# A change to a kernel

A Trainium2 kernel in Tile. Each change is traced through the code before it is run; then its result is given, and at the end why.

## The inputs

From the reference program:

~~~python
D_MODEL = 1024
BATCH = 1
SEQ = 512
DEPTH = 1
SC_WIDTH = D_MODEL // 4
SC_GROUPS = 4
SC_KERNEL = 3
SB_HEAD_DIM = 64
SB_HEADS = (D_MODEL // 4) // SB_HEAD_DIM
SB_WIDTH = SB_HEADS * SB_HEAD_DIM
SB_BLOCK = 128
SSM_INNER = D_MODEL // 2
SSM_HEAD_DIM = 64
SSM_HEADS = SSM_INNER // SSM_HEAD_DIM
SSM_GROUPS = 2
SSM_STATE = 64
SSM_CONV = 4
SSM_CHUNK = 256
SSM_CONV_DIM = SSM_INNER + 2 * SSM_GROUPS * SSM_STATE
N_BRANCH = 3
FFN_HIDDEN = -(-8 * D_MODEL // (3 * 256)) * 256
NORM_EPS = 1e-6
N_MOD = 6
PROJ_SIZES = (SC_WIDTH, SC_WIDTH, SC_WIDTH,
              SB_WIDTH, SB_WIDTH, SB_WIDTH,
              SSM_INNER, SSM_CONV_DIM, SSM_HEADS,
              D_MODEL, D_MODEL, D_MODEL)
IN_PROJ = sum(PROJ_SIZES)
kernel_name = "hybrid_shortconv_stickbreak_ssd_block"
_drawn_inputs = setup_inputs
def setup_inputs(seed: int = 0) -> dict:
    key = jax.random.key(seed)
    ks = jax.random.split(key, 24)
    f32 = jnp.float32
    def nrm(k, shape, fan_in):
        return jax.random.normal(k, shape, f32) * (fan_in ** -0.5)
    def gain(k, shape):
        return 1.0 + 0.05 * jax.random.normal(k, shape, f32)
    dt0 = jnp.exp(jax.random.uniform(ks[14], (DEPTH, SSM_HEADS), f32,
                                     jnp.log(1e-3), jnp.log(1e-1)))
    return {
        "x": jax.random.normal(ks[0], (BATCH, SEQ, D_MODEL), f32),
        "c": jax.random.normal(ks[1], (BATCH, D_MODEL), f32),
        "mod_w": nrm(ks[2], (DEPTH, D_MODEL, N_MOD * D_MODEL), D_MODEL),
        "mod_b": 0.02 * jax.random.normal(ks[3], (DEPTH, N_MOD * D_MODEL), f32),
        "g_pre_mix": gain(ks[4], (DEPTH, D_MODEL)),
        "g_post_mix": gain(ks[5], (DEPTH, D_MODEL)),
        "g_pre_ffn": gain(ks[6], (DEPTH, D_MODEL)),
        "g_post_ffn": gain(ks[7], (DEPTH, D_MODEL)),
        "w_in": nrm(ks[8], (DEPTH, D_MODEL, IN_PROJ), D_MODEL),
        "sc_conv_w": nrm(ks[9], (DEPTH, SC_KERNEL, SC_WIDTH), SC_KERNEL),
        "ssm_conv_w": nrm(ks[10], (DEPTH, SSM_CONV, SSM_CONV_DIM), SSM_CONV),
        "ssm_conv_b": 0.02 * jax.random.normal(ks[11], (DEPTH, SSM_CONV_DIM), f32),
        "ssm_dt_bias": dt0 + jnp.log(-jnp.expm1(-dt0)),
        "ssm_a_log": jnp.log(jax.random.uniform(ks[12], (DEPTH, SSM_HEADS), f32, 1.0, 16.0)),
        "ssm_d": 1.0 + 0.1 * jax.random.normal(ks[13], (DEPTH, SSM_HEADS), f32),
        "ssm_norm_w": gain(ks[15], (DEPTH, SSM_INNER)),
        "w_sc_out": nrm(ks[16], (DEPTH, SC_WIDTH, D_MODEL), SC_WIDTH),
        "w_sb_out": nrm(ks[17], (DEPTH, SB_WIDTH, D_MODEL), SB_WIDTH),
        "w_ssm_out": nrm(ks[18], (DEPTH, SSM_INNER, D_MODEL), SSM_INNER),
        "w_o": nrm(ks[19], (DEPTH, D_MODEL, D_MODEL), D_MODEL),
        "w_ffn_in": nrm(ks[20], (DEPTH, D_MODEL, 2 * FFN_HIDDEN), D_MODEL),
        "w_ffn_out": nrm(ks[21], (DEPTH, FFN_HIDDEN, D_MODEL), FFN_HIDDEN),
    }
def setup_inputs(seed=0):
    import zlib
    import numpy as np
    out = dict(_drawn_inputs(seed))
    spreads = {}
    factors = {'ssm_conv_b': 8.0, 'ssm_d': 8.0, 'ssm_norm_w': 5.535}
    for name, (base, spread) in spreads.items():
        noise = np.random.default_rng([zlib.crc32(name.encode()), seed]).standard_normal(out[name].shape)
        drawn = base * np.exp(spread * noise) if base else spread * noise
        out[name] = __import__('jax').numpy.asarray(drawn.astype(out[name].dtype))
    for name, factor in factors.items():
        out[name] = (out[name] * factor).astype(out[name].dtype)
    return out
~~~

## The kernel

This version passes the check below. Parts that the changes do not touch are left out, as marked.

~~~python
from contextlib import ExitStack, nullcontext
import concourse.bass as bass
import concourse.tile as tile
from concourse import mybir
from concourse._compat import with_exitstack
F32 = mybir.dt.float32
FR = mybir.dt.float32r
AF = mybir.ActivationFunctionType
ALU = mybir.AluOpType
PSUM = bass.MemoryType.PSUM
P = 128
T = 512
NTB = T // P
D = 1024
KD = D // P
# ... lines 16 to 26 left out
def hybrid_block(ctx: ExitStack, tc, x, c, mod_w, mod_b, g_pre_mix, g_post_mix, g_pre_ffn,
# ... lines 28 to 31 left out
    vec, act, pool, pe = nc.vector, nc.scalar, nc.gpsimd, nc.tensor
# ... lines 33 to 36 left out
    cp = ctx.enter_context(tc.tile_pool(name="cp", bufs=1))
    wp = ctx.enter_context(tc.tile_pool(name="wp", bufs=4))
    sm = ctx.enter_context(tc.tile_pool(name="sm", bufs=2))
    gp = ctx.enter_context(tc.tile_pool(name="gp", bufs=1))
    ps = ctx.enter_context(tc.tile_pool(name="ps", bufs=8, space=PSUM))
    def bank(name):
        return ps.tile([P, 512], F32, tag="bank", name=name)
    def half(hf):
        return slice(hf * 512, hf * 512 + 512)
    def blk(tb):
        return slice(tb * P, (tb + 1) * P)
    act.preload_act_table_set("natural_log_exp_and_others")
    hh = gp.tile([P, KD, T], FR, tag="h_hi", name="hh")
    hl = gp.tile([P, KD, T], FR, tag="h_lo", name="hl")
    tq = ctx.enter_context(tc.tile_pool(name="tq", bufs=1, side="right"))
    def q2(name, dt=F32):
        return tq.tile([P, 512], dt, tag="q2", name=name, bufs=12)
    ma = ExitStack()
    tp = ma.enter_context(tc.tile_pool(name="tp", bufs=1))
    def t2(name, dt=F32):
        return tp.tile([P, 512], dt, tag="t2", name=name, bufs=NT2)
    c8 = cp.tile([P, KD], F32, name="c8")
    nc.scalar.dma_start(c8, c[0].rearrange("(p r) -> p r", r=KD))
    def raw_tile():
        return wp.tile([P, 2048], F32, tag="wraw", name="wraw", bufs=3)
# ... lines 62 to 70 left out
    def load_wx(k):
        wr = [t2("wxr")[:, 0:256], t2("wxr")[:, 0:384]]
# ... lines 73 to 76 left out
    xn = [[t2("xn") for _ in range(2)] for _ in range(NTB)]
    wrs = {}
    for tb in range(NTB):
        for hf in range(2):
            nc.sync.dma_start(xn[tb][hf], x[blk(tb), half(hf)])
# ... lines 82 to 92 left out
    def load_rows(eng, parts):
        for r0, src in parts:
            s2 = src.rearrange("a (r q) -> (a r) q", q=P)
            r0 = r0 + 32 if r0 >= 32 else r0
            eng.dma_start(rows[r0:r0 + s2.shape[0], :], s2)
# ... lines 98 to 104 left out
    pool.affine_select(out=ident, in_=ident, compare_op=ALU.not_equal, fill=1.0, base=0,
                       pattern=[[-1, P]], channel_multiplier=1)
    ones = cp.tile([P, P], F32, name="ones")
    pool.memset(ones, 1.0)
    onesr = cp.tile([P, P], FR, name="onesr")
    pool.memset(onesr.bitcast(F32), 1.0)
    dtb = cp.tile([P, 8], F32, name="dtb")
    aneg = cp.tile([P, 8], F32, name="aneg")
    dsk = cp.tile([P, 8], F32, name="dsk")
    def load_late():
        load_rows(nc.gpsimd, late)
        nc.gpsimd.dma_start(dtb, ssm_dt_bias[0].partition_broadcast(P))
        nc.gpsimd.dma_start(aneg, ssm_a_log[0].partition_broadcast(P))
        nc.gpsimd.dma_start(dsk, ssm_d[0].partition_broadcast(P))
# ... lines 119 to 127 stand in the diff
        pe.matmul(o, wlo, xhi, start=False, stop=stop)
    def sigm(dst, src):
        act.activation(dst, src, AF.Exp, scale=-1.0)
        act.activation(dst, dst, AF.Ln, bias=one_c)
        act.activation(dst, dst, AF.Exp, scale=-1.0)
    chunks, pieces, raws = [], [], []
    at = {"dma": 0, "split": 0, "use": 0, "raw": 0}
    def w_cols(src, c0, n=256):
        chunks.append(("cols", [[(0, KD, src[:, c0:c0 + n])]], n, n // P))
    def w_rows(src, k0, nk, fs, ncol):
        chunks.append(("rows", [[(0, nk, src[k0 * P:(k0 + nk) * P, fs])]], ncol,
                       nk * ncol // 1024))
    def load_chunk():
        kind, groups, ncol, npc = chunks[at["dma"]]
        at["dma"] += 1
        if kind == "wino":
            pieces.extend((kind, None, None, g) for g in groups)
            return
        got = []
        for parts in groups:
            raw = raw_tile()[:, 0:KD * 256 if kind != "cols" else KD * ncol]
            raw = raw.rearrange("p (k n) -> p k n", n=ncol)
            for k0, nk, src in parts:
                src = src if kind == "mod" else src.rearrange("(k p) n -> p k n", k=nk)
                nc.sync.dma_start(raw[:, k0:k0 + nk, :], src)
            got.append(raw)
        if kind == "mod":
            raws.append(got[0])
# ... lines 156 to 167 stand in the diff
        nk = {"cols": KD, "v": 2, "rows": 1024 // n}[kind]
        hi = wp.tile([P, 1024], FR, tag="whi", name="whi")[:, 0:nk * n]
        lo = wp.tile([P, 1024], FR, tag="wlo", name="wlo")[:, 0:nk * n]
        hi = hi.rearrange("p (k n) -> p k n", n=n)
        lo = lo.rearrange("p (k n) -> p k n", n=n)
        ks = slice(j * nk, (j + 1) * nk)
        if kind == "cols":
            split(hi, lo, raw[:, :, blk(j)])
        else:
            split(hi[:, :, 0:ncol], lo[:, :, 0:ncol], raw[:, ks, :])
        if kind == "v":
            split(hi[:, :, 256:264], lo[:, :, 256:264], wdr[:, ks, :])
        pieces[at["split"]] = (hi, lo)
        at["split"] += 1
    def split_to(n):
        while at["split"] < min(n, n_pieces):
            with tc.high_priority() if at["split"] < 5 else nullcontext():
                split_piece()
    def piece():
        i = at["use"]
        at["use"] += 1
# ... lines 189 to 200 stand in the diff
    def wino_src(u, i, g):
        c0 = g * FFN + (2 * u + i) * P
        return w_ffn_in[:, c0:c0 + P].rearrange("(k p) n -> p k n", k=8)
    def wino_load(u, i):
        if i and u in (1, 2):
            units[u][i] = []
            for a in range(2):
                raw = late_pool["fp"].tile([P, 2, T], F32, tag="f4", name="rawf", bufs=NU)
                for g in range(2):
                    nc.sync.dma_start(raw[:, g].rearrange("p (k n) -> p k n", k=4),
                                      wino_src(u, i, g)[:, 4 * a:4 * a + 4])
                units[u][i].append(raw)
            return
        if i and u % 2 or (u, i) == (0, 1):
            raw = late_pool["fp"].tile([P, 2048], F32, tag="raw4", name="wraw", bufs=1)
        else:
            raw = raw_tile()
        raw = raw.rearrange("p (g k n) -> p g k n", g=2, k=8)
        for g in range(2):
# ... lines 220 to 248 stand in the diff
        at["raw"] += 1
        while len(raws) <= i:
            load_chunk()
        return raws[i]
    V = cp.tile([P, 72], F32, name="V")
    b1p = cp.tile([P, KD], F32, name="b1p")
    sc8 = cp.tile([P, KD], F32, name="sc8")
    ss = sm.tile([P, NTB, 2], F32, name="ss1", bufs=1)
    rs = sm.tile([P, NTB], F32, name="rs1", bufs=1)
    px = {}
    def start_pre(k):
        mw2 = mws.pop(k).rearrange("p r j n -> p r (j n)")
        acc = t2("smacc").rearrange("p (a n) -> p a n", a=2)
        for r in range(2):
            act.activation(acc[:, r, :], mw2[:, r], AF.Copy, scale=sc8[:, r:r + 1])
        return mw2, acc
    def start_mod(k, pre=None):
        mw2, acc = pre or start_pre(k)
        for r in range(2, KD):
            vec.scalar_tensor_tensor(acc[:, r % 2, :], mw2[:, r], sc8[:, r:r + 1],
                                     acc[:, r % 2, :], op0=ALU.mult, op1=ALU.add)
        out_ = sm.tile([P, 256], F32, tag="macc", name="macc")
        vec.tensor_tensor(out_, acc[:, 0, :], acc[:, 1, :], ALU.add)
        return out_
    def start_col(k, acc):
# ... lines 274 to 277 left out
        vec.tensor_scalar(col[:, 0:1], pm[:, 0:1], V[:, R_MODB + k:R_MODB + k + 1], None,
                          op0=ALU.add)
        vec.tensor_scalar(col[:, 1:2], pm[:, 1:2], b1p[:, k:k + 1],
                          V[:, R_GMIX + k:R_GMIX + k + 1], op0=ALU.add, op1=ALU.mult)
# ... lines 282 to 287 left out
    def start_lo(k, h32, ts):
        vec.tensor_tensor(hl[:, k, ts], h32[:, ts], hh[:, k, ts].bitcast(F32), ALU.subtract)
    def start_w(k):
        wr = wrs.pop(k)
        wh = wp.tile([P, NX * P], FR, tag="whi", name="wxh")
        wl = wp.tile([P, NX * P], FR, tag="wlo", name="wxl")
        for r_, cs in zip(wr, (slice(0, 256), slice(256, 640))):
            act.copy(wh[:, cs], r_)
            pool.tensor_tensor(wl[:, cs], r_, wh[:, cs].bitcast(F32), ALU.subtract)
# ... lines 297 to 304 left out
    def squares(tb, eng2):
        act.activation(t2("sqx"), xn[tb][0], AF.Square, accum_out=ss[:, tb, 0:1])
        if eng2 is act:
            act.activation(t2("sqx"), xn[tb][1], AF.Square, accum_out=ss[:, tb, 1:2])
        else:
            vec.scalar_tensor_tensor(t2("sqx"), xn[tb][1], 1.0, xn[tb][1], op0=ALU.mult,
                                     op1=ALU.mult, accum_out=ss[:, tb, 1:2])
    def x_scale(t0):
        tr = slice(t0, t0 + 2)
        vec.tensor_tensor(rs[:, tr], ss[:, tr, 0], ss[:, tr, 1], ALU.add)
        rstd_from(rs[:, tr], rs[:, tr], D)
        for tb in (t0, t0 + 1):
# ... lines 317 to 319 left out
    with tc.manual_schedule(engines={ET.PE, ET.DVE, ET.Activation, ET.Pool}):
        act.activation(sc8, c8, AF.Exp, scale=-1.0)
        vec.tensor_scalar(sc8, sc8, 1.0, None, op0=ALU.add)
# ... lines 323 to 331 left out
        h32 = t2("h32")
        vec.tensor_copy(V[:, 0:24], pv[:, 0:24])
        vec.tensor_scalar(b1p, V[:, R_MODB + 8:R_MODB + 16], 1.0, None, op0=ALU.add)
# ... lines 335 to 357 left out
        for k in range(KD):
# ... lines 359 to 376 left out
            if more:
# ... lines 378 to 380 left out
                h32 = t2("h32")
# ... lines 382 to 408 left out
    tmpt = t2("tmpt")
# ... lines 410 to 414 left out
    for q in range(2):
        s_ = t2("sel32")
        s4 = s_.rearrange("p (h t) -> p h t", h=4)
# ... lines 418 to 425 left out
    def ssm_conv(m, src):
        xp = tp.tile([P, T + 3], F32, tag="xp", name="xp", bufs=2)
        pool.memset(xp[:, 0:3], 0.0)
        act.copy(xp[:, 3:], src)
        cv = t2("cv")
        def wcol(k):
            return V[:, R_SSM + 6 * k + m:R_SSM + 6 * k + m + 1]
        vec.tensor_scalar(cv, xp[:, 3:], wcol(3), V[:, R_CB + m:R_CB + m + 1], op0=ALU.mult,
                          op1=ALU.add)
        for k in (2, 1, 0):
            vec.scalar_tensor_tensor(cv, xp[:, k:k + T], wcol(k), cv, op0=ALU.mult, op1=ALU.add)
        sigm(xs[m], cv)
# ... lines 438 to 443 left out
    def w_mod(part, hf, rh):
        n0 = part * D + hf * 512
        src = mod_w[:, n0:n0 + 512].rearrange("(p r) n -> p r n", r=KD)
        chunks.append(("mod", [[(0, 4, src[:, 4 * rh:4 * rh + 4, :])]], 512, 0))
    def w_proj(mp):
        cs = slice(mp * 256, (mp + 1) * 256)
        chunks.append(("cols", [[(0, 2, w_sc_out[:, cs]), (2, 2, w_sb_out[:, cs]),
# ... lines 451 to 453 left out
    chunks.append(("v", [[(0, KD, w_in[:, C_V:C_V + 256])]], 256, 4))
# ... lines 455 to 467 left out
    for _ in range(2):
# ... lines 469 to 471 left out
    for hf in range(2):
        for k0 in range(0, MF, 4):
# ... lines 474 to 486 left out
        for tb in range(NTB):
# ... lines 488 to 490 left out
    for tb in range(NTB):
# ... lines 492 to 501 left out
    vec.tensor_scalar(r_, e_, 2.0, None, op0=ALU.add)
# ... lines 503 to 510 left out
    vec.scalar_tensor_tensor(pl, pl, 1.0, r_, op0=ALU.add, op1=ALU.mult)
    vec.tensor_scalar(dt, dt, 0.0, None, op0=ALU.max)
    vec.scalar_tensor_tensor(dt, pl, 2.0, dt, op0=ALU.mult, op1=ALU.add)
# ... lines 514 to 538 left out
    def attention():
# ... lines 540 to 547 left out
        def first(pr, cb, heads, st):
            n = T - cb * P
            w = max(n, 256)
            pz = bank("pz")
            for j, h in enumerate(heads):
                for q_ in (qhi, qlo):
                    pe.matmul(pz[:, j * w:(j + 1) * w], khl[h][:, blk(cb)], q_[h][:, T - w:],
                              start=(j == 0 and q_ is qhi), stop=False, skip_group_check=True)
            zv = view(pz, cb, w)[:, :, w - n:]
            et = t2("sb_e")
            ev = view(et, cb, n)
            with tc.high_priority():
                act.activation(ev, zv, AF.Abs)
                act.activation(ev, ev, AF.Exp, scale=-1.0)
                act.activation(ev, ev, AF.Ln, bias=one_c)
                vec.scalar_tensor_tensor(ev, zv, 0.0, ev, op0=ALU.max, op1=ALU.add)
                causal(ev)
                def parts():
                    sh, sl = view(t2("sb_hi", FR), cb, n), view(t2("sb_lo", FR), cb, n)
                    vec.tensor_copy(sh, ev)
                    vec.tensor_tensor(sl, ev, sh.bitcast(F32), ALU.subtract)
                    return sh, sl
                mine = parts()
            after = [st.get((cb + 1, h)) for h in heads]
            if cb == 3:
                for j, h in enumerate(heads):
                    st[cb, h] = (ev[:, j:j + 1], mine[0], mine[1], ev)
            elif cb:
                if cb == 2:
                    pool.tensor_tensor(ev[:, :, P:], ev[:, :, P:], after[0][3], ALU.add)
                else:
                    pool.tensor_tensor(ev[:, :, P:], ev[:, :, P:], after[0][0], ALU.add)
                sums = parts()
                for j, h in enumerate(heads):
                    st[cb, h] = (ev[:, j:j + 1], sums[0], sums[1], ev)
            return zv, mine, after
# ... lines 584 to 600 left out
        def third(pr, cb, heads, av_):
            avs = [av_[:, e, :] for e in range(av_.shape[1])]
            if len(heads) < 2:
                if heads[0] % 2 == 0:
                    held.append(avs[0])
                    return
                avs.insert(0, held.pop())
            if cb == 3:
                po[pr] = bank("po")
            for e in range(2):
                pe.matmul(po[pr][own[e], cb * P:], vblk(cb, 2 * pr + e), avs[e],
                          start=(cb == 3), stop=(cb == 0), skip_group_check=True)
            if cb == 0:
                act.copy(ybh[pr], po[pr])
                vec.tensor_tensor(ybl[pr], po[pr], ybh[pr].bitcast(F32), ALU.subtract)
        po, held, two, three = {}, [], None, None
        units = []
        for pr in range(2):
            a, b, st = 2 * pr, 2 * pr + 1, {}
            units += [(pr, 3, (a, b), st), (pr, 2, (a, b), st), (pr, 1, (a,), st),
                      (pr, 1, (b,), st), (pr, 0, (a,), st), (pr, 0, (b,), st)]
        for u in units + [None, None]:
            nxt = u and u[:3] + first(*u)
# ... lines 624 to 626 left out
            two = nxt
# ... lines 628 to 634 left out
    def ssd():
# ... lines 636 to 650 left out
        for tb in (1, 3):
# ... lines 652 to 654 left out
        for tb in range(NTB):
# ... lines 656 to 662 left out
            if tb % 2:
                yield
        ptb = bank("ptb")
        for tb in range(2):
            pe.transpose(ptb[:, tb * P:(tb + 1) * P], xs[4][:, tb * P:(tb + 1) * P], ident)
        btok = tp.tile([P, 2, P], F32, name="btok", bufs=1)
        act.copy(btok, ptb[:, 0:256].rearrange("p (a n) -> p a n", a=2))
        pr = bank("pr")
        for tb in range(NTB):
            pe.transpose(pr[0:8, tb * P:(tb + 1) * P], acs[:, tb, :], ident)
        acr = t2("acr", FR)
        pool.memset(acr.bitcast(F32), 0.0)
        vec.tensor_copy(acr[0:8, :], pr[0:8, :])
        vec.tensor_tensor(acr[32:40, :], pr[0:8, :], acr[0:8, :].bitcast(F32), ALU.subtract)
        wend = sm.tile([P, 2, 8], F32, name="wend")
        vec.tensor_tensor(wend, acs[:, 4:5, :].to_broadcast([P, 2, 8]), acs[:, 0:2, :],
                          ALU.subtract)
        act.activation(wend, wend, AF.Exp)
        xend = []
        for tb in range(2):
            xe = t2("xend")
            vec.tensor_tensor(v8(xe), xdt[tb],
                              wend[:, tb, :].unsqueeze(2).to_broadcast([P, 8, 64]), ALU.mult)
            xend.append(xe)
        yield
        cbm = []
        for g in range(2):
            bz = bzs[g]
            for ch in range(2):
                m_ = q2("cbm")
# ... lines 693 to 698 left out
                act.copy(m_[:, 0:384], pcb[:, 0:384])
# ... lines 700 to 703 left out
                cbm.append(m_)
        yield
# ... lines 706 to 710 left out
        prev = t2("prev")
        pool.memset(prev, 0.0)
        for g in range(2):
            gs = slice(g * 64, (g + 1) * 64)
            act.copy(prev[gs, g * 256:(g + 1) * 256], pst[gs, 0:256])
        prev = v8(prev)
        yield
        def decays(h):
# ... lines 719 to 721 left out
            ce = t2("ce")
            act.activation(ce[:, 0:256], pb[:, 256:512], AF.Exp)
            decs = []
            for ch in range(2):
                dec = t2("dec")
                for j in range(2):
                    tb = 2 * ch + j
                    n = 256 - j * P
                    vec.tensor_scalar(dec[:, j * 256:j * 256 + n], pb[:, tb * P:tb * P + n],
                                      acs[:, tb, h:h + 1], 0.0, op0=ALU.subtract, op1=ALU.min)
# ... lines 732 to 734 left out
                decs.append(dec)
            vec.tensor_tensor(ce[:, 0:256], ce[:, 0:256], xs[5][:, 256:512], ALU.mult)
            return decs, ce
        def apply(m, two):
            py = bank("py")
            for ch in range(2):
                for j in range(2):
                    tb = 2 * ch + j
                    n = 256 - j * P
                    for e, (decs, ce) in enumerate(two):
# ... lines 745 to 747 left out
            for e, (decs, ce) in enumerate(two):
                pe.matmul(py[own[e], 256:512], prev[:, 2 * m + e, :], ce[:, 0:256], start=False,
                          stop=True, skip_group_check=True)
            y = t2("ys")
            vec.scalar_tensor_tensor(y, xs[m], dcol[:, m:m + 1], py, op0=ALU.mult, op1=ALU.add)
            ys.append(y)
        queue = []
        for h in range(8):
            queue.append(decays(h))
            yield
            if len(queue) > 2:
                apply(h // 2 - 1, (queue.pop(0), queue.pop(0)))
        apply(3, queue)
        yield
        while len(zs) < 4:
            yield
        for g in range(2):
            sq = [t2("sqy") for _ in range(2)]
# ... lines 766 to 769 left out
            pool.tensor_tensor(sq[0], sq[0], sq[1], ALU.add)
            sh, sl = t2("sqh", FR), t2("sql", FR)
            split(sh, sl, sq[0])
            yield
# ... lines 774 to 776 left out
            rg = t2("rg")
            rstd_from(rg, pg, 256)
            for j in range(2):
# ... lines 780 to 782 left out
                split(ych[m], ycl[m], ys[m])
        yield
# ... lines 785 to 790 left out
    yah = [q2("yah", FR) for _ in range(2)]
    yal = [q2("yal", FR) for _ in range(2)]
    cvs = []
    for m in range(2):
        p1 = bank("pscc")
        cm_tile(p1, piece())
        cc = t2("cc")
        act.copy(cc, p1)
        cvs.append(cc)
    pump()
    for m in range(2):
# ... lines 802 to 804 left out
        up = tp.tile([P, T + 3], F32, tag="xp", name="up", bufs=2)
# ... lines 806 to 811 left out
        for k in (1, 0):
            vec.scalar_tensor_tensor(cv, up[:, k:k + T], wcol(k), cv, op0=ALU.mult, op1=ALU.add)
    for m in range(2):
# ... lines 815 to 818 left out
        split(yah[m], yal[m], cvs[m])
    for m in range(4):
        pz = bank("pzz")
        cm_tile(pz, piece())
        sg = t2("sgz")
        sigm(sg, pz)
        vec.tensor_tensor(sg, sg, pz, ALU.mult)
        zs.append(sg)
        pump()
    def gate():
# ... lines 829 to 831 left out
        gt = t2("gate")
        sigm(gt, pgt)
        return gt
    gts = [gate() for _ in range(6)]
    G1 = [t2("G1") for _ in range(2)]
    SH, SC = [], []
    rows_of = {2: (G1, g_post_mix, 0.0), 3: (SH, None, 0.0), 4: (SC, g_pre_ffn, 1.0)}
    def mods_in_turn(steps, rest, parts_):
        def row(part, hf, am):
            dsts, gain, plus = rows_of[part]
            dst = dsts[hf]
# ... lines 843 to 845 left out
            if gain is None:
                act.copy(dst, pm)
            else:
                vec.scalar_tensor_tensor(dst, pm, plus, dst, op0=ALU.add, op1=ALU.mult)
        last = None
        for part, hf in steps:
            if hf == 0 and part in (3, 4):
                rows_of[part][0].extend(q2("SHSC") for _ in range(2))
# ... lines 854 to 857 left out
                                    gain[0, hf * 512:hf * 512 + 512].partition_broadcast(P))
            acc = sm.tile([P, 512], F32, tag="macc2", name="macc2", bufs=1)
            for rh in range(2):
                mw = mod_chunk()
                for r in range(4):
                    c_ = sc8[:, 4 * rh + r:4 * rh + r + 1]
                    if rh + r == 0:
                        act.activation(acc, mw[:, r], AF.Copy, scale=c_)
                    else:
                        vec.scalar_tensor_tensor(acc, mw[:, r], c_, acc, op0=ALU.mult,
                                                 op1=ALU.add)
                if rh == 0:
                    yield
                    if last is not None:
# ... lines 872 to 877 stand in the diff
            if rest:
                yield
        yield
        row(*last)
    mh, ml, merged = [], [], []
    def split_merged():
        mh.append(t2("mh", FR))
        ml.append(t2("ml", FR))
        split(mh[-1], ml[-1], merged.pop(0))
    sides.append(mods_in_turn([(p_, hf) for p_ in (2, 3, 4) for hf in range(2)], True,
                              lambda: (t2("mah", FR), t2("mah", FR))))
    for mp in range(4):
        nxt = []
        if mp < 3:
            nxt = [gate() for _ in range(6)]
        else:
            while sides:
                pump()
        for j in range(2):
            m = 2 * mp + j
            hi, lo = piece()
            acc = None
            for b, (k0, nk, bh, bl) in enumerate(((0, 2, yah, yal), (2, 2, ybh, ybl),
                                                  (4, 4, ych, ycl))):
                pb = bank("pbr")
                for k in range(nk):
                    mm3(pb, hi[:, k0 + k, :], lo[:, k0 + k, :], bh[k], bl[k], k == 0,
# ... lines 905 to 909 left out
                elif m < 7:
                    nc.gpsimd.dma_start(acc, gt, accum_op=ALU.add)
                else:
                    vec.tensor_tensor(acc, acc, gt, ALU.add)
            if merged:
                split_merged()
            merged.append(acc)
            if m == 7:
                split_merged()
        gts = nxt
    hbh = gp.tile([P, 4, 4, 256], FR, tag="h_hi", name="hbh")
    hbl = gp.tile([P, 4, 4, 256], FR, tag="h_lo", name="hbl")
    x1 = gp.tile([P, NTB, D], F32, tag="x16", name="x1")
    for tb in range(NTB):
        nc.gpsimd.dma_start(x1[:, tb, :], x[blk(tb), :])
    def wo_mm(pos, tb, w, k):
        for hf in range(2):
            mm3(pos[hf], mh[k][:, blk(tb)], ml[k][:, blk(tb)], w[0][:, 0, half(hf)],
                w[1][:, 0, half(hf)], k == 0, k == KD - 1)
    sts, xms = {}, {}
    def chain_sq(tb, pos):
        st = sts[tb] = sm.tile([P, 6], F32, tag="st", name="st", bufs=4)
        for hf in range(2):
            act.activation(t2("sq2"), pos[hf], AF.Square, accum_out=st[:, hf:hf + 1])
    def chain_norm(tb, pos):
        st = sts[tb]
        vec.tensor_tensor(st[:, 0:1], st[:, 0:1], st[:, 1:2], ALU.add)
# ... lines 937 to 951 stand in the diff
        rstd_from(st[:, 5:6], st[:, 3:4], D)
    def chain_h2(tb):
        for hf in range(2):
            vec.scalar_tensor_tensor(xms[tb][hf], xms[tb][hf], sts[tb][:, 5:6], SH[hf],
                                     op0=ALU.mult, op1=ALU.add)
    def h2_tr(tb):
        pts = []
        for q in range(2):
            pt = bank("pt2")
            for j in range(4):
                pe.transpose(pt[:, blk(j)], xms[tb][q][:, blk(j)], ident)
            pts.append(pt.rearrange("p (k t) -> p k t", k=4))
        return pts
    raws2 = {}
    def h2_tiles(tb):
        for q, p3 in enumerate(h2_tr(tb)):
            split(hbh[:, q, :, blk(tb)], hbl[:, q, :, blk(tb)], p3)
            raws2[q, tb] = q2("braw").rearrange("p (k t) -> p k t", k=4)
            act.copy(raws2[q, tb], p3)
    def late_mm(tb):
        for k in range(KD - LATE, KD):
            wo_mm(pos[tb], tb, ws[k], k)
    todo = []
    for tp2 in range(2):
        tbs = (2 * tp2, 2 * tp2 + 1)
        pos = {tb: [bank("pwo") for _ in range(2)] for tb in tbs}
        ws = {}
        for k in range(KD - LATE):
            ws[k] = piece()
            for tb in tbs:
                wo_mm(pos[tb], tb, ws[k], k)
            if todo and k >= 2:
                h2_tiles(todo.pop(0))
        for k in range(KD - LATE, KD):
            ws[k] = piece()
        if tp2:
            break
        for tb in tbs:
            late_mm(tb)
# ... lines 991 to 996 stand in the diff
    def f4_tile(name, dt=F32):
        return fp.tile([P, 2, T], dt, tag="f4", name=name, bufs=NU)
    def temp(tag, n, bufs=1):
        return fx.tile([P, n], F32, tag=tag, name=tag, bufs=bufs)
    lo_t, hi_t = slice(0, 256), slice(256, 512)
    tb_of = {1: 0, 2: 1, 3: 2, 5: 3}
# ... lines 1003 to 1010 stand in the diff
        at["use"] += 1
        split_to(i + ahead)
        hi, lo = pieces[wino0 + WINO.index((u, q))]
        flush()
        for g in range(2):
            cs = slice(g * 256, g * 256 + 256)
            for k in range(4):
                if q in tb_of:
                    xh, xl = hbh[:, tb_of[q], k, :], hbl[:, tb_of[q], k, :]
                else:
                    xh, xl = (t_[k // 2][:, k % 2, :] for t_ in tx[q])
                for part, (a_, b_) in enumerate(((hi, xh), (hi, xl), (lo, xh))):
                    pe.matmul(o[:, cs], a_[:, g, k, :], b_,
# ... lines 1024 to 1037 stand in the diff
        c2 = two(temp("c2", 1024))
        vec.tensor_tensor(c2[:, 0, :], p7, u2, ALU.add)
# ... lines 1040 to 1049 stand in the diff
        fls.append([lo[:, m, :] for m in range(2)])
    def f_split(u):
        if u < 4:
            for parts_ in (fhs, fls):
                parts_.append([q2("fparts", FR) for _ in range(2)])
            for m in range(2):
                split(fhs[u][m], fls[u][m], f4s[u][:, m, :])
        else:
            f_parts(u, *[fo.tile([P, 2, T], FR, tag="f4o", name="fparts", bufs=4) if u < 6
                         else f4_tile("fparts", FR) for _ in range(2)])
    f4s, fhs, fls, pts = [], [], [], {}
# ... lines 1061 to 1200 stand in the diff
    def mah_late():
        t_ = wp.tile([P, 1024], FR, tag="whi", name="mah")
        return t_[:, 0:512], t_[:, 512:1024]
    so = sm.tile([P, NTB, 4], F32, name="so", bufs=1)
    y0 = gp.tile([P, NTB, 512], F32, tag="h_hi", name="y0")
    tt = gp.tile([P, 8, 512], F32, tag="h_lo", name="tt")
    G2 = [tt[:, 0, :], tt[:, 1, :]]
    rows_of[5] = (G2, g_post_ffn, 0.0)
    def fo_mm(o, tb, w, k0, cs):
        for k in range(2):
            mm3(o[:, cs], fhs[k0 // 2][k][:, blk(tb)], fls[k0 // 2][k][:, blk(tb)],
                w[0][:, k, cs], w[1][:, k, cs], k0 + k == 0, k0 + k == MF - 1)
    NPF = MF // 2
    for hf in range(2):
# ... lines 1215 to 1218 left out
        for i in range(NPF - LATE):
# ... lines 1220 to 1224 left out
            if hf == 0:
                if i == 0:
                    sides.append(mods_in_turn([(5, hf) for hf in range(2)], False, mah_late))
# ... lines 1228 to 1232 left out
        for tb, acc, cs in groups:
# ... lines 1234 to 1242 left out
            if cs.stop < 512:
                vec.tensor_tensor(so[:, tb, 0:1], so[:, tb, 0:1], so[:, tb, 1:2], ALU.add)
            if n == 1:
                vec.tensor_scalar(so[:, tb, 3:4], so[:, tb, 0:1], 1.0 / D, EPS, op0=ALU.mult,
                                  op1=ALU.add)
            if cs.stop < 512:
                continue
            xt = x1[:, tb, :]
# ... lines 1251 to 1254 left out
            def fin(eng, ys_, c0, n_):
                eng.scalar_tensor_tensor(xt[:, c0:c0 + n_], ys_, r, xt[:, c0:c0 + n_],
                                         op0=ALU.mult, op1=ALU.add)
# ... lines 1258 to 1265 left out
def kernel(**inputs):
# ... lines 1267 to 1270 left out
    arrays, args = {}, []
    for name in _INS:
        a = _np.ascontiguousarray(inputs[name])
        arrays[f"in_{name}_dram"] = a
        args.append(nc.dram_tensor(f"in_{name}_dram", a.shape, mybir.dt.from_np(a.dtype),
                                   kind="ExternalInput").ap())
    for i, (shape, dtype) in enumerate(_OUTS):
        args.append(nc.dram_tensor(f"out_{i}_dram", shape, mybir.dt.from_np(_np.dtype(dtype)),
                                   kind="ExternalOutput").ap())
    with tile.TileContext(nc) as tc:
        hybrid_block(tc, *args)
    r = _run(nc, [arrays], core_ids=[0])
    return r.results[0]["out_0_dram"]
~~~

## The check

Each version is built for the chip and then run in the instruction-level simulator with its race detector on. The run must end, and the outputs must be finite and agree with the reference within bounds. A version can fail by a data race, a semaphore race, a deadlock, NaN or inf, wrong values, a read of memory that it has not written, or a refusal by the build. The simulator fills memory that was never written with NaN and refuses most reads of bytes that still belong to an earlier tile. Tile gives a tile its slot at its first write; tiles of one tag take their slots in the order in which the code first writes them, while other ready work may be reordered; a deadlock over slots is found when the kernel is built.

## Change 1, to the kernel above

~~~diff
--- before.py
+++ after.py
@@ -119,9 +119,16 @@
     def rstd_from(dst, ssum, n):
         act.activation(dst, ssum, AF.Ln, scale=1.0 / n, bias=eps_c)
         act.activation(dst, dst, AF.Exp, scale=-0.5)
-    def split(hi, lo, src):
+    lows_ = []
+    def split(hi, lo, src, defer=False):
         act.copy(hi, src)
-        vec.tensor_tensor(lo, src, hi.bitcast(F32), ALU.subtract)
+        if defer:
+            lows_.append(lambda: vec.tensor_tensor(lo, src, hi.bitcast(F32), ALU.subtract))
+        else:
+            vec.tensor_tensor(lo, src, hi.bitcast(F32), ALU.subtract)
+    def lows():
+        while lows_:
+            lows_.pop(0)()
     def mm3(o, whi, wlo, xhi, xlo, start, stop):
         pe.matmul(o, whi, xhi, start=start, stop=False)
         pe.matmul(o, whi, xlo, start=False, stop=False)
@@ -156,12 +163,12 @@
         for j in range(npc):
             for raw in got:
                 pieces.append((kind, raw, ncol, j))
-    def split_piece():
+    def split_piece(defer=False):
         while at["split"] >= len(pieces):
             load_chunk()
         kind, raw, ncol, j = pieces[at["split"]]
         if kind == "wino":
-            pieces[at["split"]] = wino_piece(*j)
+            pieces[at["split"]] = wino_piece(*j, defer)
             at["split"] += 1
             return
         n = {"cols": P, "v": 264, "rows": ncol}[kind]
@@ -189,12 +196,12 @@
         split_to(i + LOOK)
         return pieces[i]
     NU = MF // 2
-    WINO = [(u, q) for u in range(3) for q in (1, 2)]
+    WINO = [(0, 1), (1, 1), (0, 2), (2, 1), (1, 2), (2, 2)]
     WINO += [(u, q) for q in (5, 7, 6, 4) for u in range(2)]
-    WINO += [(0, 3), (2, 5), (1, 3), (2, 4), (2, 7), (2, 6)]
-    WINO += [(3, 5), (3, 1), (3, 4), (2, 3), (3, 6), (3, 7), (3, 2)]
+    WINO += [(0, 3), (2, 5), (1, 3), (2, 4), (3, 5), (2, 6), (3, 1), (2, 7), (3, 4), (2, 3)]
+    WINO += [(3, q) for q in (6, 2, 7)]
     for u in range(4, NU):
-        WINO += [(u, 5), (u - 1, 3)] + [(u, q) for q in (1, 4, 6, 7, 2)]
+        WINO += [(u, 5), (u - 1, 3)] + [(u, q) for q in (1, 4, 6, 2, 7)]
     WINO.append((NU - 1, 3))
     units = {u: {} for u in range(NU)}
     late_pool = {}
@@ -220,29 +227,42 @@
             nc.sync.dma_start(raw[:, g], wino_src(u, i, g))
         units[u][i] = [raw[:, :, 4 * a:4 * a + 4].rearrange("p g k n -> p g (k n)")
                        for a in range(2)]
-    def wsum(u, eng):
+    def wsum_tile():
+        return late_pool["fx"].tile([P, 2, 512], F32, tag="wsum", name="wsum", bufs=2)
+    def wsum(u):
         un = units[u]
-        un["s"] = late_pool["fx"].tile([P, 2, 512], F32, tag="wsum", name="wsum", bufs=2)
-        eng.tensor_tensor(un["s"], un[1][0], un[1][1], ALU.add)
-    def wsum3(u, eng):
+        un["s"] = wsum_tile()
+        if u > 1:
+            vec.tensor_tensor(un["s"], un[1][0], un[1][1], ALU.add)
+            return
+        for g in range(2):
+            nc.sync.dma_start(un["s"][:, g].rearrange("p (k n) -> p k n", k=4),
+                              wino_src(u, 1, g)[:, 0:4])
+        nc.gpsimd.dma_start(un["s"], un[1][1], accum_op=ALU.add)
+        nc.gpsimd.dma_start(un[1][0], un[0][0], accum_op=ALU.add)
+    def wino_piece(u, q, defer=False):
         un = units[u]
-        eng.tensor_tensor(un[1][0], un[1][0], un[0][0], ALU.add)
-    def wino_piece(u, q):
-        un = units[u]
-        for i in range(2 if u > 2 else q in (1, 2)):
+        for i in (1, 0) if u > 2 and q != 3 else range(q in (1, 2)):
             if i not in un:
                 wino_load(u, i)
-        if q == 5 and u > 1:
-            wsum(u, vec)
-        if u > 1 and q == (7 if u == 2 else 4):
-            wsum3(u, vec)
         src = {1: (0, 0), 2: (0, 1), 4: (1, 1), 7: (1, 0)}.get(q)
         src = un[src[0]][src[1]] if src else un["s"]
         hi = wp.tile([P, 1024], FR, tag="whi", name="whi").rearrange("p (g n) -> p g n", g=2)
         lo = wp.tile([P, 1024], FR, tag="wlo", name="wlo").rearrange("p (g n) -> p g n", g=2)
-        split(hi, lo, src)
+        split(hi, lo, src, True)
         if q in (5, 6):
-            nc.gpsimd.dma_start(un["s"], un[0][q - 5], accum_op=ALU.add)
+            lows_.append(lambda: nc.gpsimd.dma_start(un["s"], un[0][q - 5], accum_op=ALU.add))
+        if not defer:
+            lows()
+        i = WINO.index((u, q)) + 1
+        nxt = WINO[i] if i < len(WINO) else (0, 0)
+        if nxt[1] == 5 and nxt[0] > 1:
+            for k in (1, 0) if nxt[0] > 2 else ():
+                if k not in units[nxt[0]]:
+                    wino_load(nxt[0], k)
+            wsum(nxt[0])
+        if u > 1 and q == 6:
+            vec.tensor_tensor(un[1][0], un[1][0], un[0][0], ALU.add)
         return [t_.rearrange("p g (k n) -> p g k n", k=4) for t_ in (hi, lo)]
     def mod_chunk():
         i = at["raw"]
@@ -872,6 +892,8 @@
                         row(*last)
             nc.gpsimd.dma_start(acc[0:1, :], mod_b[n0:n0 + 512].unsqueeze(0), accum_op=ALU.add)
             yield
+            if not rest:
+                yield
             am = parts_()
             split(*am, acc)
             last = (part, hf, am)
@@ -937,15 +959,16 @@
         rstd_from(st[:, 2:3], st[:, 0:1], D)
         for hf in range(2):
             vec.tensor_tensor(pos[hf], pos[hf], G1[hf], ALU.mult)
-    def chain_x1(tb, pos, junk, engs=(vec, vec)):
-        st, xms[tb] = sts[tb], []
-        xvs = [x1[:, tb, half(hf)] for hf in range(2)]
-        for hf, xv in enumerate(xvs):
+    def chain_x1(tb, pos, junk):
+        st = sts[tb]
+        for hf in range(2):
+            xv = x1[:, tb, half(hf)]
             vec.scalar_tensor_tensor(xv, pos[hf], st[:, 2:3], xv, op0=ALU.mult, op1=ALU.add)
             act.activation(junk(), xv, AF.Square, accum_out=st[:, 3 + hf:4 + hf])
-        for hf, xv in enumerate(xvs):
-            xms[tb].append(q2("xm"))
-            engs[hf].tensor_tensor(xms[tb][hf], xv, SC[hf], ALU.mult)
+    def chain_xm(tb):
+        xms[tb] = [q2("xm") for _ in range(2)]
+        for hf in range(2):
+            vec.tensor_tensor(xms[tb][hf], x1[:, tb, half(hf)], SC[hf], ALU.mult)
     def chain_norm2(tb):
         st = sts[tb]
         vec.tensor_tensor(st[:, 3:4], st[:, 3:4], st[:, 4:5], ALU.add)
@@ -991,6 +1014,7 @@
             chain_sq(tb, pos[tb])
             chain_norm(tb, pos[tb])
             chain_x1(tb, pos[tb], lambda: t2("sq2"))
+            chain_xm(tb)
             chain_norm2(tb)
             chain_h2(tb)
             todo.append(tb)
@@ -1003,8 +1027,9 @@
     tx = {}
     later = []
     def flush():
-        while later:
-            later.pop(0)()
+        go, later[:] = later[:], []
+        for f_ in go:
+            f_()
     wino0 = at["use"]
     def step(u, q, o, start, stop, ahead=4):
         i = at["use"]
@@ -1024,14 +1049,14 @@
                               start=(start and g + k + part == 0),
                               stop=(stop and k == 3 and part == 2), skip_group_check=True)
     def gated(dst, g, u, sg):
-        sigm(sg, g)
-        def products():
-            vec.tensor_tensor(dst, sg, g, ALU.mult)
-            vec.tensor_tensor(dst, dst, u, ALU.mult)
-        later.append(products)
+        def function():
+            s_ = sg()
+            act.activation(s_, g, AF.Silu)
+            later.append(lambda: vec.tensor_tensor(dst, s_, u, ALU.mult))
+        later.append(function)
     def gated_m0(f4, c_, hi_tokens):
         t0 = 256 * hi_tokens
-        gated(f4[:, 0, t0:t0 + 256], c_[:, 0:256], c_[:, 256:512], temp("sg0", 256))
+        gated(f4[:, 0, t0:t0 + 256], c_[:, 0:256], c_[:, 256:512], lambda: temp("sg0", 256))
     def two(t_):
         return t_.rearrange("p (a t) -> p a t", a=2)
     def gated_m1(f4, p4, p5, p7, u2):
@@ -1040,10 +1065,12 @@
         vec.scalar_tensor_tensor(c2[:, 1, :], p5, -1.0, c2[:, 0, :], op0=ALU.mult,
                                  op1=ALU.subtract)
         vec.tensor_tensor(c2[:, 0, :], p4, c2[:, 0, :], ALU.subtract)
-        gated(two(f4[:, 1, :]), c2[:, :, 0:256], c2[:, :, 256:512], two(temp("sg1", 512)))
-    def third_of(f4, p5, u2):
+        gated(two(f4[:, 1, :]), c2[:, :, 0:256], c2[:, :, 256:512],
+              lambda: two(temp("sg1", 512)))
+    def third_of(u, p5, u2):
+        step(u, 3, p5, False, True)
         vec.tensor_tensor(u2, p5, u2, ALU.add)
-        gated_m0(f4, u2, 1)
+        gated_m0(f4s[u], u2, 1)
     def f_parts(u, hi, lo):
         split(hi, lo, f4s[u])
         fhs.append([hi[:, m, :] for m in range(2)])
@@ -1061,140 +1088,166 @@
     rest = ctx.enter_context(ExitStack())
     rest.enter_context(tc.manual_schedule(engines={ET.PE, ET.DVE, ET.Activation, ET.Pool}))
     if True:
+        def begin(n):
+            while at["split"] < wino0 + n:
+                split_piece(True)
         late_mm(2)
         chain_sq(2, pos[2])
         chain_norm(2, pos[2])
         late_mm(3)
-        chain_x1(2, pos[2], lambda: t2("sq2"), (pool, pool))
-        split_to(wino0 + 2)
+        begin(2)
+        chain_x1(2, pos[2], lambda: t2("sq2"))
+        lows()
+        chain_xm(2)
         chain_sq(3, pos[3])
         chain_norm2(2)
+        chain_norm(3, pos[3])
         ma.close()
         fp = ctx.enter_context(tc.tile_pool(name="fp", bufs=1, reuse_waits="tile"))
         fxs = ExitStack()
         fx = fxs.enter_context(tc.tile_pool(name="fx", bufs=1, reuse_waits="tile"))
         late_pool.update(fp=fp, fx=fx)
-        split_to(wino0 + 3)
-        chain_h2(2)
-        chain_norm(3, pos[3])
-        for u in range(3):
-            wino_load(u, 1)
         pb_ = {1: [], 5: [], 6: [], 7: [], 4: []}
-        def fresh(q, ahead=4):
+        def fresh(q, ahead=0):
             u = len(pb_[q])
             pb_[q].append(bank(f"pf{q}"))
             step(u, q, pb_[q][-1], True, True, ahead)
         u2s = [temp("u2", 512, 2) for _ in range(2)] + [f4_tile("u2f")[:, 0, :]]
-        def first(u, ahead):
-            fresh(1, ahead)
+        def first(u):
+            fresh(1)
             act.copy(u2s[u], pb_[1][u])
+        def sixth(ahead=0):
+            u = len(pb_[6])
+            fresh(6, ahead)
+            vec.tensor_tensor(u2s[u], pb_[6][u], u2s[u], ALU.add)
         ta, b22, t3_ = (f4_tile(n) for n in ("tar", "b22", "t3r"))
         def k4(t_, u):
             return t_[:, u, :].rearrange("p (k t) -> p k t", k=4)
         def tx_tiles(q):
             tx[q] = [[q2("tx", FR).rearrange("p (k t) -> p k t", k=2) for _ in range(2)]
                      for _ in range(2)]
-        def parts_of(q, t_, u):
+        def parts_of(q, t_, u, defer=False):
             for k0 in (0, 2):
                 ts = slice(u * P, (u + 1) * P)
                 h_, l_ = (t__[k0 // 2][:, :, ts] for t__ in tx[q])
-                split(h_, l_, k4(t_, u)[:, k0:k0 + 2, :])
+                split(h_, l_, k4(t_, u)[:, k0:k0 + 2, :], defer)
         tks = [slice(u * P, (u + 1) * P) for u in range(2)]
         def t1_of(u):
             vec.tensor_tensor(k4(ta, u), raws2[0, u], pts[u][0], ALU.subtract)
-            split(hbh[:, 3, :, tks[u]], hbl[:, 3, :, tks[u]], k4(ta, u))
+            split(hbh[:, 3, :, tks[u]], hbl[:, 3, :, tks[u]], k4(ta, u), True)
             act.copy(k4(b22, u), pts[u][1])
-        first(0, 3)
-        chain_x1(3, pos[3], lambda: temp("sg1", 512), (vec, pool))
-        step(0, 2, pb_[1][0], False, True, 3)
+            lows()
+        for u in range(3):
+            wino_load(u, 1)
+            if u < 2:
+                wsum(u)
+        begin(3)
+        first(0)
+        lows()
+        begin(4)
+        first(1)
+        chain_x1(3, pos[3], lambda: temp("sg1", 512))
+        chain_h2(2)
+        step(0, 2, pb_[1][0], False, True, 0)
         pts[0] = h2_tr(2)
-        first(1, 3)
-        wsum(0, pool)
+        lows()
+        begin(5)
         chain_norm2(3)
+        chain_xm(3)
+        lows()
         chain_h2(3)
-        step(1, 2, pb_[1][1], False, True, 3)
+        first(2)
+        begin(6)
         t1_of(0)
-        first(2, 3)
+        step(1, 2, pb_[1][1], False, True, 0)
         pts[1] = h2_tr(3)
-        wsum(1, pool)
+        begin(7)
         t1_of(1)
-        step(2, 2, pb_[1][2], False, True, 3)
-        wsum3(0, pool)
+        step(2, 2, pb_[1][2], False, True, 0)
+        begin(8)
+        lows()
+        act.preload_act_table_set("silu_and_others")
+        fresh(5)
         tx_tiles(7)
         for u in range(2):
             vec.tensor_tensor(k4(t3_, u), k4(b22, u), pts[u][0], ALU.subtract)
-            parts_of(7, t3_, u)
-        for u in range(2):
-            pool.tensor_tensor(k4(ta, u), k4(ta, u), k4(b22, u), ALU.add)
-        f4s.append(f4_tile("f4"))
-        gated_m0(f4s[0], pb_[1][0], 0)
-        fresh(5, 3)
-        wsum3(1, pool)
-        for u in range(1, 3):
+            parts_of(7, t3_, u, True)
+        lows()
+        begin(9)
+        for u in range(3):
             f4s.append(f4_tile("f4"))
             gated_m0(f4s[u], pb_[1][u], 0)
             flush()
-        fresh(5, 3)
+        lows()
+        fresh(5)
         tx_tiles(6)
+        begin(10)
         for u in range(2):
-            parts_of(6, ta, u)
-        fresh(7, 3)
+            vec.scalar_tensor_tensor(k4(ta, u), k4(ta, u), -1.0, k4(b22, u), op0=ALU.mult,
+                                     op1=ALU.subtract)
+            parts_of(6, ta, u, True)
+        lows()
+        fresh(7)
+        begin(11)
+        lows()
+        fresh(7)
+        begin(12)
         for u in range(2):
-            pool.tensor_tensor(k4(ta, u), raws2[1, u], k4(ta, u), ALU.subtract)
-        fresh(7, 3)
+            vec.tensor_tensor(k4(ta, u), raws2[1, u], k4(ta, u), ALU.add)
+        lows()
         tx_tiles(4)
+        sixth()
         for u in range(2):
-            fresh(6, 3 + u)
-            vec.tensor_tensor(u2s[u], u2s[u], pb_[6][u], ALU.subtract)
+            parts_of(4, ta, u, True)
+        lows()
+        begin(13)
+        lows()
+        sixth(3)
         for u in range(2):
-            parts_of(4, ta, u)
-        for u in range(2):
-            fresh(4)
+            fresh(4, 4 - u)
+            flush()
             gated_m1(f4s[u], pb_[4][u], pb_[5][u], pb_[7][u], u2s[u])
             split(hbh[:, 2, :, tks[u]], hbl[:, 2, :, tks[u]], k4(b22, u))
-        step(0, 3, pb_[5][0], False, True)
-        third_of(f4s[0], pb_[5][0], u2s[0])
-        fresh(5)
-        step(1, 3, pb_[5][1], False, True)
-        third_of(f4s[1], pb_[5][1], u2s[1])
-        fresh(4)
-        fresh(7)
-        fresh(6)
-        vec.tensor_tensor(u2s[2], u2s[2], pb_[6][2], ALU.subtract)
-        gated_m1(f4s[2], pb_[4][2], pb_[5][2], pb_[7][2], u2s[2])
-        p5, u2, third = pb_[5][2], u2s[2], None
-        def third_at(u, p5, u2):
-            step(u, 3, p5, False, True)
-            third_of(f4s[u], p5, u2)
-        third = lambda args=(2, p5, u2): third_at(*args)
+        third_of(0, pb_[5][0], u2s[0])
+        fresh(5, 4)
+        third_of(1, pb_[5][1], u2s[1])
+        fresh(4, 4)
+        third = None
         for u in range(3, NU):
             f4s.append(f4_tile("f4"))
             last = u == NU - 1
             p5 = bank("pf5")
             step(u, 5, p5, True, True)
-            if u > 3:
+            if u == 3:
+                sixth(4)
+            else:
                 third()
             if last:
                 t_ = fp.tile([P, 2, 2, T], FR, tag="raw4", name="fparts", bufs=1)
                 f_parts(0, t_[:, 0], t_[:, 1])
-            p1, u2 = bank("pf1"), temp("u2", 512, 2)
+            p1 = bank("pf1")
             step(u, 1, p1, True, True)
-            act.copy(u2, p1)
+            if u == 3:
+                fresh(7, 4)
+                gated_m1(f4s[2], pb_[4][2], pb_[5][2], pb_[7][2], u2s[2])
+            p6 = bank("pf6")
+            act.copy(p6, p1)
             p4 = bank("pf4")
             step(u, 4, p4, True, True)
             if u == 3:
-                third()
-            p6 = bank("pf6")
-            step(u, 6, p6, True, True)
-            vec.tensor_tensor(u2, u2, p6, ALU.subtract)
+                third_of(2, pb_[5][2], u2s[2])
+            step(u, 6, p6, False, True)
+            u2 = temp("u2", 512, 2)
+            act.copy(u2, p6)
+            step(u, 2, p1, False, True)
+            gated_m0(f4s[u], p1, 0)
             p7 = bank("pf7")
             step(u, 7, p7, True, True)
             gated_m1(f4s[u], p4, p5, p7, u2)
-            step(u, 2, p1, False, True)
-            gated_m0(f4s[u], p1, 0)
-            third = lambda args=(u, p5, u2): third_at(*args)
+            third = lambda a_=(u, p5, u2): third_of(*a_)
         f_split(1)
         third()
+        flush()
     flush()
     fxs.close()
     fo = ctx.enter_context(tc.tile_pool(name="fo", bufs=1, reuse_waits="tile"))
~~~

### Trace

1. Hunks in order.
- `split` gains `defer`; subtracts queue in `lows_` and `lows()` drains it.
- `split_piece(defer)` passes the flag on. `WINO` is reordered.
- `wsum`/`wino_piece`: for u<2 the sum `s` (tag `wsum`, bufs 2) comes from DMAs; for u>1 `wsum` runs before the next q=5, and the add into `un[1][0]` follows q=6.
- `mods_in_turn`: one more yield when `rest` is false.
- `chain_x1` loses the xm products to `chain_xm`.
- `flush`, `gated`: two stages, with Silu and a lambda for the temp.
- `third_of` now does its own step.
- Main phase: explicit `begin(n)`, negated `ta`, and `p6` seeded by `act.copy(p6, p1)`.

2. Closures. Could a deferred subtract see another call's `hi`, `lo`, `src`? They are parameters of `split`, one cell per call. In `wino_piece` the lambda reads `un` and `q`; the reassigned name is `i`, not these. `un["s"]` is set once per u. Closed.

3. Is each `lo` traced before its matmul? Pieces 0 and 1 are drained before `first(0)`. `begin(3)`: piece 2, drained after `first(0)`, used by `step(0, 2,...)`. `begin(4)`: piece 3, drained after `h2_tr(2)`, used by `first(2)`. `begin(5)`: piece 4, drained after `chain_xm(3)`, used by `step(1, 2,...)`. `begin(6)`: piece 5, drained inside `t1_of(0)`. Piece 6 drains in `t1_of(1)`, piece 7 after `begin(8)`, piece 8 before the second `fresh(5)`, piece 9 before `fresh(7)`, 10 and 11 before the first `sixth()`, 12 before `sixth(3)`. From 13 on `split_to` passes no defer, and `if not defer: lows()` closes it.

4. Slots of `whi`/`wlo` (bufs 4): for piece n it is enough that the use of n-4 is already traced. Piece 4 follows `first(0)`; piece 7 follows `first(2)` (index 3); piece 9 follows `step(2, 2,...)` (index 5); piece 12 follows the first `fresh(7)` (index 8). `fresh(4, 4)` at index 12 splits to 16 pieces: 15 needs 11, traced in `sixth(3)`. Default ahead 4 at index 14 reaches 17, needing 13, traced. The step order for u=3 is (3,5),(2,6),(3,1),(2,7),(3,4),(2,3),(3,6),(3,2),(3,7), equal to `WINO`. For u=4: 5, (3,3), 1, 4, 6, 2, 7, also equal. No slot cycle.

5. Contents of `s` and `un[1][0]`. For u=0, `s` is loaded from DRAM with the (1,0) half, then accumulates `un[1][1]`; the add of `un[0][0]` into `un[1][0]` therefore cannot spoil it. q=5 reads `s`, then adds `un[0][0]`; q=6 reads, then adds `un[0][1]`; q=3 reads last. The DMA lambda sits after the `lo` lambda in the list, so tile order holds. For u=2 and above `wsum` runs after the loads `for k in (1, 0)` (u=2 loaded by the explicit loop), and q=7 comes after q=6 in every row. These match the old sums.

6. Slots of the sources. `s2` is made after (0,3) with its subtract drained; `s3` after (2,4), (1,3) being index 16; `s4` after (3,7), (2,3) being earlier. `wraw` (bufs 3): (3,0) takes the slot of (0,0), whose last DMA belongs to piece 10; (4,1) and (4,0) follow (2,6). `raw4`: (3,1) follows (0,4) and (0,7). All free in time. Tag f4: two for (1,1), two for (2,1), u2f, ta, b22, t3r, then f4s 0..2 make eleven, and `NU` is 22/2 = 11. f4s[3] is written after ta and b22 end.

7. Signs. `ta` becomes -ta-b22, so product 6 is negated; `sixth` adds where a subtract stood. Then `raws2[1, u] + ta` equals the old difference. In the loop `p6` = p1 plus negated p6: the old `u2`, taken before `step(u, 2, p1,...)` is traced. Equal.

8. Does the start=False group on `p6` add to the ACT-written seed? The Trainium skill's PSUM page says ACT writes leave the bits alone and a matmul without first_mm adds only where the bit is set. So the bank's last PE user matters. `step` writes both `cs` halves, 128 partitions, after one start: all 512 columns set. A `pt2` bank is the risk: if each of its four transposes sets first_mm, only the last quarter keeps its bits. Counting banks in write order from pos as 0..3: pf1 4, 5; pt2 6, 7; pf1 8; pt2 9, 10; pf5 11, 12; pf7 13, 14; pf6 15, 16; pf4 17, 18; pf5 19; pf4 20; pf5 21; pf6 22; pf1 23; pf7 24; the seeded bank is 25. If slots rotate, 14, 15, 17 and 18 overwrite every pt2 slot, and 25 follows pf4 number 17. Later seeds follow `step` tiles too. Rotation itself is not printed; twelve full tiles after the pt2 releases make a leftover unlikely.

9. `flush` stages. The right side copies before clearing, so new entries wait for the next flush. Loop of three: f0; m0,f1; m1,f2; then m2 in `fresh(5)`. sg0 (bufs 1) is thus read before its next write. gated_m1(0): fm in u=1's step, mm in the explicit `flush()`, before c2 is rewritten. After u=3: m and fm at (4,5), mm at (3,3); c2 is free by the next gated_m1. At the end: third's step, `flush()`, outer `flush()` run mm, f, m. Nothing remains.

10. Operands: the Silu product reads at most one PSUM input (`u`) with `s_` in SBUF; `act.copy(p6, p1)` reads and writes PSUM in fp32, legal on ScalarE. Silu is a listed function, and Copy is in every set. A later Ln/Exp needs another set; the ScalarE page says a load is put before activations needing one.

11. q2 (12): SH/SC 4, braw 4, xm 4; tx7 takes four released by `chain_h2(3)`, tx6 the rest, tx4 those of braw after `ta` is updated. `chain_norm(3)` now precedes `ma.close()`, before G1's pool ends. PSUM: at the seed pf5_2, pf5_3, pf1_3 and at most pf4_2, pf7_2 are live, under eight.

12. The extra yield: part 5 goes from 5 yields to 7, so eight resumptions finish G2. The pump lines around `for i in range(NPF - LATE)` and LATE are left out; 11-LATE trips leave room for small LATE, but this is unproved. The hold of the `mah` slot is still one pump, since the yield sits before `parts_()`.

13. Weighing: no printed line fails. The riskiest access is the accumulation onto `act.copy(p6, p1)`, likely closed by `step` writing both halves of the bank that precedes it in its slot. Residual doubt lies in bank rotation and the unseen pump count. The forecast is a pass.

Verdict before the run: it passes the check (chance of passing: 75 in 100).

### Result

The version passed the check. It also gave the right result on a Trainium2 chip.

## Why change 1 passed

A near version deadlocked:

~~~text
DeadlockException: Deadlock detected!
Tile wraw_4646 (needed by I-4647, InstDMACopy from kernel.py::227) is waiting for a slot of tag 'wraw' (without tag= or offset=, a tile's tag is its name) of pool 'wp' (bufs=3); all of that tag's slots are held by wraw_3839, wraw_4352, wraw_4643.
Tile wraw_4877 (needed by I-4878, InstDMACopy from kernel.py::227) is waiting for a slot of tag 'raw4' of pool 'fp' (bufs=1); all of that tag's slots are held by wraw_4349.
Tile c2_4335 (needed by I-4336, InstTensorTensor from kernel.py::1064) is waiting for a slot of tag 'c2' (without tag= or offset=, a tile's tag is its name) of pool 'fx' (bufs=1); all of that tag's slots are held by c2_4302.
[cut]
~~~

From that version to this one:

~~~diff
--- before.py
+++ after.py
@@ -1206,4 +1206,5 @@
         for u in range(2):
             fresh(4, 4 - u)
+            flush()
             gated_m1(f4s[u], pb_[4][u], pb_[5][u], pb_[7][u], u2s[u])
             split(hbh[:, 2, :, tks[u]], hbl[:, 2, :, tks[u]], k4(b22, u))
~~~

The easiest place to break was tag `c2` (bufs=1). `gated` now works in two stages: `function` issues the Silu, and only then queues the product that reads `c2` as `u`. `flush` copies `later` before running it, so each call advances one stage.

In the loop over `fresh(4, 4 - u)`, trip 0 leaves gated_m1's `function` in `later`. On trip 1 the `flush()` inside `step` runs it and queues the product. The added `flush()` then traces that product before `gated_m1` makes the next `c2`. On trip 0 it finds the list empty.

Without the line, trip 1 writes the new `c2` first, while the product that must release the old one stands later in DVE's fixed order (`manual_schedule` includes `ET.DVE`). The message names this: c2_4335, needed by an InstTensorTensor, waits for the slot held by c2_4302. The `wraw_4646` and `raw4` waits are likely consequences, since only the `flush()` differs.

The rule comes from the code and the message: one slot, released only by a reader that stands after the next first write in the same engine's fixed order. Later `c2` tiles are safe because at least two `step` calls fall between: after u=1, `third_of(0, ...)` and `fresh(5, 4)`; in the main loop, (3,4) and (2,3) after u=2, and for example (4,5) and (3,3) after u=3.

The trace in hindsight. The forecast was right. Step 9 decided it: it follows "mm in the explicit `flush()`, before c2 is rewritten", which is the line the near version lacks. Step 13 ranked the PSUM seed riskier.

Step 8 is false twice. "pos as 0..3: pf1 4, 5" leaves out four pt2 banks that `h2_tiles` writes after `pos`; pf1 is 8, 9 and the seed 29, not 25. Every later number shifts by four, so if slots rotate the seed still follows a `step` tile. "Twelve full tiles after the pt2 releases" should be thirteen: the last release is the t3_ subtract, after the first `fresh(5)`.

The last count of step 9 is incomplete: third's step runs m and fm, `flush()` runs mm and f, and the outer `flush()` runs m. Its conclusion that nothing remains holds.

Steps 8 (rotation) and 12 (LATE, pump count) rested on unprinted facts. The pass and the chip run settle step 12 for this build; for step 8 they show only that no leftover bits spoiled the sums, not that the slots rotate.

To carry over. When a change splits deferred work into stages that each flush advances by one, count the flushes between a single-slot tile's write and its last queued reader, and check that this reader is traced before the next tile of that tag is first written on the same in-order engine.
